# A change to a kernel

A Trainium2 kernel in raw Bass. Each change is traced through the code before it is run; then its result is given, and at the end why.

## The inputs

From the reference program:

~~~python
D_MODEL = 1024
BATCH = 1
SEQ = 512
DEPTH = 2
N_MIXERS = 2
N_RWKV_LAYERS = (DEPTH + 1) // 2
N_ATTN_LAYERS = DEPTH // 2
RWKV_HEAD_SIZE = 64
RWKV_HEADS = D_MODEL // RWKV_HEAD_SIZE
RWKV_DECAY_LORA = max(32, int(round(1.8 * D_MODEL ** 0.5 / 32)) * 32)
RWKV_AAA_LORA = max(32, int(round(1.8 * D_MODEL ** 0.5 / 32)) * 32)
RWKV_MV_LORA = max(32, int(round(1.3 * D_MODEL ** 0.5 / 32)) * 32)
RWKV_GATE_LORA = max(32, int(round(0.6 * D_MODEL ** 0.8 / 32)) * 32)
RWKV_LN_EPS = 64e-5
ATTN_HEAD_DIM = 64
ATTN_HEADS = D_MODEL // ATTN_HEAD_DIM
DILATION_PAIRS = ((128, 1), (512, 4), (2048, 16))
N_GROUPS = len(DILATION_PAIRS)
BAND_BLOCK = max(w // d for w, d in DILATION_PAIRS)
NUM_BUCKETS = 32
MAX_DISTANCE = max(w for w, _ in DILATION_PAIRS)
NEG_INF = -1e30
D_FF = -(-8 * D_MODEL // (3 * 256)) * 256
RMS_EPS = 1e-6
kernel_name = "hybrid_rwkv7_dilated_attn_trunk"
~~~

The reference program's inputs, by name, type and shape:

~~~text
x: float32 [1, 512, 1024]
mix_norm: float32 [2, 1024]
ffn_norm: float32 [2, 1024]
ffn_w_in: float32 [2, 1024, 5632]
ffn_w_out: float32 [2, 2816, 1024]
rwkv_mu: float32 [1, 6, 1024]
rwkv_w_rkv: float32 [1, 3, 1024, 1024]
rwkv_w0: float32 [1, 1024]
rwkv_w1: float32 [1, 1024, 64]
rwkv_w2: float32 [1, 64, 1024]
rwkv_a0: float32 [1, 1024]
rwkv_a1: float32 [1, 1024, 64]
rwkv_a2: float32 [1, 64, 1024]
rwkv_v0: float32 [0, 1024]
rwkv_v1: float32 [0, 1024, 32]
rwkv_v2: float32 [0, 32, 1024]
rwkv_g1: float32 [1, 1024, 160]
rwkv_g2: float32 [1, 160, 1024]
rwkv_k_k: float32 [1, 1024]
rwkv_k_a: float32 [1, 1024]
rwkv_r_k: float32 [1, 1024]
rwkv_ln_w: float32 [1, 1024]
rwkv_ln_b: float32 [1, 1024]
rwkv_w_o: float32 [1, 1024, 1024]
attn_w_qkv: float32 [1, 1024, 9216]
attn_q_gain: float32 [1, 3, 64]
attn_k_gain: float32 [1, 3, 64]
attn_w_o: float32 [1, 1024, 1024]
rel_bias: float32 [32, 48]
~~~

## The kernel

This version passes the check below. Parts that the changes do not touch are left out, as marked.

~~~python
import math
from contextlib import ExitStack
import numpy as np
import concourse.bass as bass
from concourse import mybir
F32 = mybir.dt.float32
F32R = mybir.dt.float32r
ALU = mybir.AluOpType
ACT = mybir.ActivationFunctionType
P = 128
S = 512
D = 1024
KC = D // P
HD = 64
NHP = D // P
NT = S // P
CH = 64
NCH = S // CH
F = 2816
FC = F // P
# ... lines 21 to 24 left out
RAW = 2
PAN = 3
LEAD = PAN - 1
VECS = ["mix0", "ffn0", "mix1", "ffn1", "mu0", "mu1", "mu2", "mu3", "mu4", "mu5",
        "w0", "a0", "k_k", "k_a", "r_k", "ln_w", "ln_b"]
PAN_K, PAN_V, PAN_R, PAN_WA, PAN_G = 0, 2, 3, 11, 12
# ... lines 31 to 50 stand in the diff
N_LEV = 6
C_HALF = C_LEV + (N_LEV - 1) * CH
C_RESET = C_HALF + CH
C_OH = C_RESET + 512
N_CONST = C_OH + 3 * 384
def shape_constants():
    c = np.zeros((P, N_CONST), np.float32)
    i = np.arange(P)
    same = lambda m: (i[:, None] // m) == (i[None, :] // m)
    c[:, C_ID:C_ID + P] = np.eye(P)
# ... lines 61 to 63 left out
    row, col = (i % CH)[:, None], np.arange(CH)[None, :]
# ... lines 65 to 77 left out
    for g in range(3):
# ... lines 79 to 89 left out
        at = C_OH + g * 384
# ... lines 91 to 98 left out
O_RAW = 0
O_WHI = O_RAW + RAW * 1024
O_WLO = O_WHI + PAN * 1024
O_CON = O_WLO + PAN * 1024
O_PV = O_CON + 512
N_PV = len(VECS) * KC + 6 + 5
O_SM = O_PV + 160
O_RSTD = O_SM + 96
O_X = O_RSTD + S
O_A = O_X + KC * S
O_B = O_A + 2 * KC * S
# ... lines 110 to 163 left out
O_FT = O_A + 6 * S
O_XG = O_B
# ... lines 166 to 175 left out
assert O_DW + S <= O_B
# ... lines 177 to 180 left out
O_PT = O_A
O_QH, O_QL, O_HEADR = O_A + 4 * S, O_A + 5 * S, TOTAL - P
N_PT = 4
# ... lines 184 to 190 stand in the diff
            for at, end in zip(cuts, cuts[1:]):
                with ExitStack() as placed:
                    if at:
                        placed.enter_context(nc.sbuf_tensor(f"before_{name}{at}", [P, at], dtype))
                    seen.append((at, end, placed.enter_context(nc.sbuf_tensor(f"{name}{at}", [P, end - at], dtype))))
            return seen
        def window(seen, off, n, lo, hi):
            for at, end, tensor in seen:
                if at <= off < end:
# ... lines 200 to 202 left out
        banks = [ctx.enter_context(nc.psum_tensor(f"bank{i}", [P, 512], F32)) for i in range(8)]
# ... lines 204 to 210 left out
        def f(off, n=S, lo=0, hi=P):
            return window(as_f32, off, n, lo, hi)
        def r(off, n=S, lo=0, hi=P):
            return window(as_f32r, off, n, lo, hi)
        def rf(off, n=S, lo=0, hi=P):
            return r(off, n, lo, hi).bitcast(F32)
        def con(c, n=P, lo=0, hi=P):
            return f(O_CON + c, n, lo, hi)
        def vec(name, k, lo=0, hi=P):
            return f(O_PV + VECS.index(name) * KC + k, 1, lo, hi)
        def kol(c, lo=0, hi=P):
            return f(O_PV + c, 1, lo, hi)
        def xk(k):
            return f(O_X + k * S)
# ... lines 225 to 242 left out
        def proj_of_key(hp):
            return 2 * hp - 3
        def proj_of_value(hp):
            return 2 * hp - 2
        T_WO0 = PAN_PROJ
        T_IN0 = T_WO0 + KC
        T_OUT0 = T_IN0 + 2 * FC
        T_QKV = T_OUT0 + KC
        T_WO1 = T_QKV + 9 * NHP
# ... lines 252 to 267 stand in the diff
        SIDE = {0: [("w", 1), ("kk", 1), ("b_tr", 0), ("bonus", 1), ("akv", 0), ("mean", -1), ("var", -1),
                    ("first", 1), ("bsc", 1), ("ksc", 1), ("g", -1)],
                1: [("a", 1), ("v_tr", 0), ("a_tr", 0), ("k_tr", 0), ("akv", 0), ("first", 1), ("bsc", 1), ("ksc", 1)]}
        SIDE_TURN = {b: {use: n for n, use in enumerate(each_iteration(SIDE[b]))} for b in SIDE}
        def side_read(eng, b, name, hp):
            eng.wait_ge(s[f"bank{b}_free"], SIDE_TURN[b][name, hp] + 1)
        def projected(eng):
            for b in range(2):
                eng.wait_ge(s[f"tile_free{b}"], (T_WO0 + 1 - b) // 2)
# ... lines 277 to 283 left out
        def att_step(b, name, hp):
# ... lines 285 to 290 left out
            base = lambda it: 8 + 10 * (it - 1) if it else 0
            if name == "lse":
                return base(hp + 1) + (8 if hp < NHP - 1 else 1)
            if name == 8:
                return base(hp + 1)
            return base(hp) + (name + 1 + (name == 7) if hp else name)
        def att_read(eng, b, name, hp):
            eng.wait_ge(s[f"bank{b}_free"], att_turn(b, name, hp) + 1)
        NORM_ACC = [O_TMP + 2 * S] + [x + 5 * S for x in NORM_TMP]
        def p_of(t):
# ... lines 301 to 307 stand in the diff
                return PAN_QKV + t - T_QKV
            return PAN_OUT1 + (FC * (t - T_OUT1 + 1) - 1) // 8
        def full(eng, t):
            eng.wait_ge(s["dense"], TILE_AT[t])
        def freed(t):
            return s[f"tile_free{t % 2}"]
        block = ctx.enter_context(nc.Block())
        @block.sync
        def _(sp):
            for k in range(KC):
                sp.dma_start(hk(k), xT[k * P:(k + 1) * P, :]).then_inc(s[f"x_in{k}"], 16)
                if k == 0:
                    sp.dma_start(con(C_ONES), const[:, C_ONES:C_ONES + P]).then_inc(s["ones_in"], 16)
                if k == 1:
                    sp.dma_start(f(O_PV, N_PV), pvec).then_inc(s["vec_in"], 16)
            def panel(p):
                if p >= RAW and is_split(p - RAW):
                    sp.wait_ge(s["w_lo"], split_of(p - RAW) + 1)
                elif p >= RAW:
                    sp.wait_ge(s["dense"], PANEL_AT[p - RAW])
                sp.dma_start(f(O_RAW + p % RAW * 1024, 1024), stream[p]).then_inc(s[f"w_raw{p % RAW}"], 16)
            for p in range(PAN_PROJ + RAW):
                panel(p)
                if p == 1:
                    sp.dma_start(f(O_OH, 3 * 384, 0, 33), const[0:33, C_OH:C_OH + 3 * 384]).then_inc(s["oh_in"], 16)
                    sp.dma_start(f(O_REL, 48, 0, 33), rel33).then_inc(s["oh_in"], 16)
                    sp.dma_start(con(C_ID), const[:, C_ID:C_ID + P]).then_inc(s["con_in"], 16)
                    sp.dma_start(con(C_HEAD, 2 * P), const[:, C_HEAD:C_HEAD + 2 * P]).then_inc(s["con_in"], 16)
            full(sp, T_WO0 - 1)
            sp.dma_start(f(O_CM, N_CM), const[:, C_SCORE:C_OH]).then_inc(s["mask_in"], 16)
            def gate_weights(hp):
                if hp >= 2:
                    sp.wait_ge(s["a_ps"], hp - 1)
                sp.dma_start(f(O_LWA + hp % 2 * 2 * P, 2 * P).rearrange("p (l n) -> p l n", l=2),
                             lora_out[:, 0:2, hp * P:(hp + 1) * P]).then_inc(s[f"lwa_in{hp % 2}"], 16)
            def output_gate_weights(hp):
                if hp >= 2:
                    sp.wait_ge(s["g_ps"], hp - 1)
                sp.dma_start(f(O_LWG + hp % 2 * 2 * P, 2 * P).rearrange("p (l n) -> p l n", l=2),
                             lora_out[:, 2:4, hp * P:(hp + 1) * P]).then_inc(s[f"lwg_in{hp % 2}"], 16)
# ... lines 348 to 351 left out
            sp.wait_ge(s["bias_dma"], 48)
            for g in range(3):
                rows = bias_rows[g * 16 * 384:(g + 1) * 16 * 384]
                copies = bias_copies[g * 16 * P * 384:(g + 1) * 16 * P * 384]
                sp.dma_start(copies.rearrange("(h i u) -> h i u", h=16, i=P),
                             bass.AP(tensor=rows.tensor, offset=g * 16 * 384, ap=[[384, 16], [0, P], [1, 384]]))\
                    .then_inc(s["bias_rep"], 16)
            for k in range(-1, NHP - 1):
                if k + 3 < NHP:
                    gate_weights(k + 3)
                for p in (PAN_PROJ + 2 * (k + 2), PAN_PROJ + 2 * (k + 2) + 1):
                    if p < PAN_WO0 + RAW:
                        panel(p)
                if k >= 1:
                    output_gate_weights(k + 1)
# ... lines 367 to 372 stand in the diff
                if 0 <= hp < NHP and i in (7, 8):
                    h = i - 7
                    if hp == 0 and h == 0:
                        sp.wait_ge(s["bias_rep"], 48)
                        sp.wait_ge(s["hd_lo"], FC)
                        full(sp, T_QKV - 1)
                    if hp:
                        att_read(sp, 2 + h, (h, 3), hp - 1)
                    for g, at, width in ((0, 0, 2 * P), (1, 2 * P, P), (2, 3 * P, P)):
                        src = bass.AP(tensor=bias_copies.tensor, offset=(g * 16 + 2 * hp + h) * P * 384 + P - 1,
                                      ap=[[383, P], [1, width]])
                        sp.dma_start(f(O_BIAS + h * S + at, width), src).then_inc(s[f"bias_in{h}"], 16)
            out_k = out.rearrange("(k p) t -> k p t", p=P)
            for m in range(KC):
                sp.wait_ge(freed(T_OUT1 + m), (T_OUT1 + m) // 2 + 1)
                sp.dma_start(out_k[m], xk(m)).then_inc(s["out_done"], 16)
            sp.wait_ge(s["out_done"], 16 * KC)
        @block.tensor
        def _(pe):
            def mm(out, lhsT, rhs, start=True, stop=True):
                return nc.tensor.matmul(out, lhsT, rhs, start=start, stop=stop, skip_group_check=True)
# ... lines 394 to 402 stand in the diff
                    if j == 0 or col == 0:
                        pe.wait_ge(s["w_lo"], q + 1)
                    if gate:
                        pe.wait_ge(s[gate], gate0 + j + 1)
                    w_hi = r(O_WHI + q % PAN * 1024 + col * P, P)
                    w_lo = r(O_WLO + q % PAN * 1024 + col * P, P)
                    mm(bank[:, :], w_hi, rhs_hi(j), j == 0, False)
                    mm(bank[:, :], w_hi, rhs_lo(j), False, False)
                    last = mm(bank[:, :], w_lo, rhs_hi(j), False, j == chunks - 1)
                    if col == 7 or j == chunks - 1:
                        last.then_inc(s["dense"], 1)
            def norm_sum(n):
                pe.wait_ge(s["sq_sum"], KC * n)
                pe.wait_ge(s["ln_norm"], n)
                mm(NORM_SUM[:, :], con(C_ONES), f(NORM_ACC[n])).then_inc(s["norm_ps"], 1)
# ... lines 418 to 421 left out
            def raw(p, c):
                return f(O_RAW + p % RAW * 1024 + c * P, P)
            def plain(t, mixed, gate):
                if t >= 2:
                    pe.wait_ge(freed(t), t // 2)
                pe.wait_ge(s[f"w_raw{t % RAW}"], 16 * (t // RAW + 1))
# ... lines 428 to 430 left out
                last.then_inc(s["dense"], 1)
            def decay_and_gate(t):
                pe.wait_ge(freed(t), t // 2)
                pe.wait_ge(s[f"w_raw{t % RAW}"], 16 * (t // RAW + 1))
# ... lines 435 to 440 left out
                last.then_inc(s["dense"], 1)
# ... lines 442 to 448 left out
            for t in range(PAN_R, PAN_WA):
                product(t, 8 * t, lambda c: mix_hi(0, c), lambda c: mix_lo(0, c), KC,
                        "mix_lo" if t == PAN_R else None)
            decay_and_gate(PAN_WA)
# ... lines 453 to 459 stand in the diff
                p = PAN_PROJ + n
                if c == 0:
                    pe.wait_ge(s[f"w_raw{p % RAW}"], 16 * (p // RAW + 1))
                    if n:
                        pe.wait_ge(s["proj_sb"], n)
                mixed = O_MIXK if n % 2 else O_MIXV
                last = mm(banks[6][:, :], raw(p, c), f(mixed + c * S), c == 0, c == KC - 1)
                if c == KC - 1:
                    last.then_inc(s["dense"], 1)
            def fill(b, name, hp):
                if SIDE_TURN[b][name, hp]:
                    pe.wait_ge(s[f"bank{b}_free"], SIDE_TURN[b][name, hp])
# ... lines 472 to 490 left out
            def value_flip(hp):
                fill(1, "v_tr", hp)
                if hp:
                    pe.wait_ge(s["proj_sb"], proj_of_value(hp) + 1)
# ... lines 495 to 652 left out
            def walk(hp, c):
# ... lines 654 to 662 left out
                at = P + (c - 1) * CH if c < NCH - 1 else 0
# ... lines 664 to 686 left out
            for k in range(-1, NHP + 1):
# ... lines 688 to 761 left out
                if after:
                    k_scores(k + 1)
                project(k, 14)
# ... lines 765 to 780 stand in the diff
                            lambda c: r(O_HD + (FC + c) * S), FC, "hd_lo" if m == 0 else None, FC * n)
            feed_forward(0, T_IN0, PAN_IN0, T_OUT0, PAN_OUT0)
            def qkv(hp, g, kind):
                return O_QN + (hp % 2 * 6 + g * 2 + kind) * S
            def fill_att(b, name, hp):
                if att_turn(b, name, hp):
                    pe.wait_ge(s[f"bank{b}_free"], att_turn(b, name, hp))
            def projection_aux(hp, i):
                g, kind = divmod(i, 3)
# ... lines 790 to 797 left out
                else:
                    pe.wait_ge(freed(T_QKV + 9 * hp + i), (T_QKV + 9 * hp + i) // 2 + 1)
# ... lines 800 to 897 left out
            feed_forward(1, T_IN1, PAN_IN1, T_OUT1, PAN_OUT1)
        @block.scalar
        def _(act):
# ... lines 901 to 903 left out
                nc.scalar.preload_act_table_set("natural_log_exp_and_others")
            def split_high(panel):
                while ahead[0] < N_SPLIT and panel_of(ahead[0]) <= panel:
# ... lines 907 to 913 stand in the diff
                    ahead[0] += 1
            def rsqrt_norm(n):
                if n:
# ... lines 917 to 920 left out
                A(f(O_RSTD), NORM_SUM[:, :], ACT.Ln, bias=kol(K_EPS), scale=1.0 / D).then_inc(s["ln_norm"], 1)
                act.wait_ge(s["ln_norm"], n + 1)
                A(f(O_RSTD), f(O_RSTD), ACT.Exp, scale=-0.5).then_inc(s["rstd"], 1)
            def round_mixed(i):
                act.wait_ge(s["mix_t"], i + 1)
                A(mix_hi(*divmod(i, KC)), f(O_TMP + i % N_TMP * S), ACT.Copy).then_inc(s["mix_hi"], 1)
# ... lines 927 to 934 left out
            for k in range(KC):
# ... lines 936 to 938 left out
                A(f(O_XX + k * S), hk(k), ACT.Identity, scale=f(O_SM + 48 + k, 1)).then_inc(s["h_part"], 1)
            def take(t, off, func=ACT.Copy):
                full(act, t)
                A(f(off), banks[t % 2][:, :], func).then_inc(freed(t), 1)
            take(PAN_K, O_KIN)
            take(PAN_K + 1, O_KIN + S)
            for g in range(3):
                act.wait_ge(s["bias_ps"], g + 1)
                A(f(O_E + g * 384, 384, 0, 16), banks[2 + g][0:16, 0:384], ACT.Copy).then_inc(s["bias_sb"], 1)
# ... lines 948 to 961 left out
            for t in range(PAN_R, PAN_PROJ):
# ... lines 963 to 965 left out
                if t == PAN_WA:
                    full(act, t)
                    A(f(O_TW, S, 0, LORA), banks[t % 2][0:LORA, :], ACT.Tanh)
                    A(f(O_TA, S, LORA, P), banks[t % 2][LORA:P, :], ACT.Copy).then_inc(freed(t), 1)
                else:
                    take(t, *OUT[t])
            def side(b, ready, out, func=ACT.Copy, in_=None, **kw):
                act.wait_ge(*ready)
                return A(out, banks[b][:, :] if in_ is None else in_, func, **kw).then_inc(s[f"bank{b}_free"], 1)
            def half(off, e, n=S):
                return f(off, n, CH * e, CH * (e + 1))
            def key_squares(hp):
                if hp:
                    act.wait_ge(s["bonus_ps"], hp)
                if hp >= 2:
                    act.wait_ge(s["proj_sb"], proj_of_key(hp) + 1)
                A(f(O_Q1), kin(hp), ACT.Square, scale=vec("k_k", hp)).then_inc(s["kk_sq"], 1)
# ... lines 983 to 988 left out
            def key_norm(hp):
                side_read(act, 0, "kk", hp)
                A(f(O_RN), f(O_RN), ACT.Ln, scale=65536.0).then_inc(s["kk_ln"], 1)
                act.wait_ge(s["kk_ln"], hp + 1)
                A(f(O_RN), f(O_RN), ACT.Exp, scale=-0.5, bias=kol(K_KKB)).then_inc(s["kk_rs"], 1)
            def decays(hp):
                act.wait_ge(s["cc"], hp + 1)
                if hp:
                    act.wait_ge(s["ar_a"], hp)
                    act.wait_ge(s["scale"], hp)
# ... lines 999 to 1003 left out
                A(bc(f(O_SM, NCH), (1, NCH), (1, 1)), mid, ACT.Exp, scale=-KAPPA).then_inc(s["ep"], 1)
            def decays_back(hp):
                if hp:
                    act.wait_ge(s["bt"], hp)
                A(f(O_EM), f(O_CC), ACT.Exp, scale=KAPPA).then_inc(s["em"], 1)
# ... lines 1009 to 1022 left out
            def keep_inverse(hp, n):
                act.wait_ge(s["u_ps"], (N_LEV - 1) * hp + n)
                lo, hi = (0, P) if n < N_LEV - 1 else (0, CH)
                A(f(O_TU + hp % 2 * 2 * S, S, lo, hi), banks[4][lo:hi, :], ACT.Copy).then_inc(s["u0_sb"], 1)
            def keep_solution(hp):
                act.wait_ge(s["z_ps"], hp + 1)
                for e in range(2):
                    A(half(O_PQ + S, e), banks[4 + e][CH * e:CH * (e + 1), :], ACT.Copy).then_inc(s["z1_sb"], 1)
# ... lines 1031 to 1042 left out
            def keep_readout(hp):
                act.wait_ge(s["ry_ps"], hp + 1)
                for e in (1, 0):
                    if e == 0:
                        act.wait_ge(s["r2_sb"], 2 * hp + 1)
                    A(bc(f(O_Y + e * CH, S - e * CH), (P, NT), (1, CH)),
                      banks[4 + e][:, 4 * CH:8 * CH].rearrange("p (q i) -> p q i", q=NT), ACT.Copy)\
                        .then_inc(s["y0_sb"], 1)
# ... lines 1051 to 1053 left out
            def deviation(hp):
# ... lines 1055 to 1058 left out
                A(f(O_RS), f(O_RS), ACT.Exp, scale=-0.5).then_inc(s["y_rs"], 1)
            def keep_projected_key(hp):
                n = proj_of_key(hp)
                act.wait_ge(s["dense"], PANEL_AT[PAN_PROJ + n])
                act.wait_ge(s["kk"], hp - 1)
                act.wait_ge(s["kp"], hp - 1)
                A(kin(hp), banks[6][:, :], ACT.Copy).then_inc(s["proj_sb"], 1)
            def keep_projected_value(hp):
                n = proj_of_value(hp)
                act.wait_ge(s["dense"], PANEL_AT[PAN_PROJ + n])
                if hp >= 2:
# ... lines 1070 to 1079 stand in the diff
            for k in range(-1, NHP + 1):
                here, after, before = 0 <= k < NHP, k + 1 < NHP, k >= 1
                if after:
# ... lines 1083 to 1113 left out
                if before:
                    deviation(k - 1)
                if here:
# ... lines 1117 to 1133 stand in the diff
                split_high(p_of(t0 + KC) + LEAD)
                rsqrt_norm(n + 1)
            def feed_forward(n, t_in, t_out):
                for i in range(FC):
                    split_high(p_of(t_in + 2 * i) + LEAD)
                    act.wait_ge(freed(t_in + 2 * i), (t_in + 2 * i) // 2 + 1)
                    A(f(O_FT + (2 + i % 2) * S), f(O_FT + i % 2 * S), ACT.Silu).then_inc(s["silu"], 1)
                    split_high(p_of(t_in + 2 * i + 1) + LEAD)
                    act.wait_ge(s["hd"], FC * n + i + 1)
                    A(r(O_HD + i * S), f(O_FT + (6 + i % 2) * S), ACT.Copy).then_inc(s["hd_hi"], 1)
# ... lines 1144 to 1146 left out
            def free(ins, b):
                ins.then_inc(s[f"bank{b}_free"], 1)
            def squares(hp, i):
                g, kind = divmod(i, 3)
                if kind < 2:
                    n, t = 6 * hp + 2 * g + kind, T_QKV + 9 * hp + i
                    act.wait_ge(freed(t), t // 2 + 1)
# ... lines 1154 to 1159 left out
                    A(r(O_QH), f(O_QQ), ACT.Copy).then_inc(s["q_sq_hi"], 1)
            def projection_aux(hp, i):
                g, kind = divmod(i, 3)
                act.wait_ge(s["aux_ps"], 9 * hp + i + 1)
                if kind < 2:
# ... lines 1165 to 1169 left out
                    A(f(O_QS), f(O_QS), ACT.Exp, scale=-0.5).then_inc(s["q_rs"], 1)
# ... lines 1171 to 1191 left out
            def combine(hp):
                att_read(act, 7, None, hp)
                A(r(O_O + hp * S), f(O_DF), ACT.Copy).then_inc(s["att_hi"], 1)
            A(r(O_HEADR, P), con(C_HEAD), ACT.Copy).then_inc(s["head_r"], 1)
# ... lines 1196 to 1234 left out
        def _(dve):
            V = nc.vector
            TT, STT, TS = V.tensor_tensor, V.scalar_tensor_tensor, V.tensor_scalar
            ahead = [0]
            def split_low(panel):
                while ahead[0] < N_SPLIT and panel_of(ahead[0]) <= panel:
                    q = ahead[0]
                    dve.wait_ge(s["w_hi"], q + 1)
                    TT(r(O_WLO + q % PAN * 1024, 1024), f(O_RAW + panel_of(q) % RAW * 1024, 1024),
                       rf(O_WHI + q % PAN * 1024, 1024), ALU.subtract).then_inc(s["w_lo"], 1)
                    ahead[0] += 1
# ... lines 1246 to 1320 left out
            def unit_key(hp):
# ... lines 1322 to 1324 left out
                STT(f(O_KK), kin(hp), vec("k_k", hp), f(O_RN), ALU.mult, ALU.mult).then_inc(s["kk"], 1)
            def bonus_terms(hp):
                dve.wait_ge(s["kp"], hp + 1)
                dve.wait_ge(s["kk_ps"], hp + 1)
                STT(f(O_Q1), f(O_A + hp * S), vec("r_k", hp), f(O_KS), ALU.mult, ALU.mult).then_inc(s["rk"], 1)
            def scale_at(hp):
                return O_SM + (8, 16, 32)[hp % 3]
            def chunk_scales(hp):
                dve.wait_ge(s["ep"], hp + 1)
                TT(f(scale_at(hp), NCH - 1).rearrange("p (c o) -> p c o", o=1),
                   bc(f(O_EP + CH, NCH * (CH + 1) - CH), (CH + 1, NCH - 1), (1, 1)),
                   f(O_SM + 1, NCH - 1).rearrange("p (c o) -> p c o", o=1), ALU.mult).then_inc(s["scale"], 1)
            def bonus(hp):
# ... lines 1338 to 1340 left out
                if hp:
                    dve.wait_ge(s["proj_sb"], proj_of_value(hp) + 1)
# ... lines 1343 to 1355 left out
            def x_masked(hp, n):
                dve.wait_ge(s["x_ps"], (N_LEV - 1) * hp + n)
                for e in range(2):
                    lev = half(O_CM + C_LEV - C_SCORE + (n - 1) * CH, e, CH)
                    TT(bc(half(O_XI, e), (CH, 8), (1, CH)),
                       banks[2 + e][CH * e:CH * (e + 1), :].rearrange("p (t j) -> p t j", t=8),
                       bc(lev, (0, 8), (1, CH)), ALU.mult).then_inc(s["x_sb"], 1)
# ... lines 1363 to 1383 left out
            def readout(hp):
                dve.wait_ge(s["ry_ps"], hp + 1)
                for e in range(2):
                    if e:
                        dve.wait_ge(s["y0_sb"], 2 * hp + 1)
                    ar = f(O_AR + hp % 2 * 2 * S + P + e * CH, 2 * S - P - e * CH)
                    TT(bc(f(O_R2 + e * CH, S - e * CH), (P, NT), (1, CH)),
                       banks[4 + e][:, 0:4 * CH].rearrange("p (q i) -> p q i", q=NT),
                       bc(ar, (2 * P, NT), (1, CH)), ALU.add).then_inc(s["r2_sb"], 1)
            def walk(hp, c):
                dve.wait_ge(s["s_ps"], 6 * hp + c)
                STT(f(O_HB + c * P, P), banks[7][:, 0:P], f(scale_at(hp) + c, 1),
                    f(O_HB + c * P, P), ALU.mult, ALU.add).then_inc(s["s_sb"], 1)
            def add_states(hp):
                dve.wait_ge(s["y_ps"], hp + 1)
                dve.wait_ge(s["y0_sb"], 2 * (hp + 1))
                n = S - P
                TT(f(O_Y + CH, n), f(O_Y + CH, n), banks[7][:, P:S], ALU.add)
                TT(f(O_Y + CH + n, CH), f(O_Y + CH + n, CH), banks[7][:, 0:CH], ALU.add).then_inc(s["y_sb"], 1)
            def centre(hp):
                dve.wait_ge(s["mean_ps"], hp + 1)
                if hp:
                    side_read(dve, 0, "g", hp - 1)
                free(TT(f(O_YC), f(O_Y), banks[0][:, :], ALU.subtract), 0)
            def gated(hp):
                dve.wait_ge(s["fin"], hp + 1)
# ... lines 1410 to 1415 stand in the diff
                .then_inc(s["one_ka"], 1)
            dve.wait_ge(s["zeroed"], 2)
            for k in range(-1, NHP + 1):
# ... lines 1419 to 1434 left out
                    walk(k - 1, 3)
                if here:
# ... lines 1437 to 1442 stand in the diff
                    x_masked(k, 3)
                if before:
                    walk(k - 1, 5)
                if after:
# ... lines 1447 to 1454 stand in the diff
                    x_masked(k, 4)
                if before:
# ... lines 1457 to 1461 left out
                if before:
                    centre(k - 1)
# ... lines 1464 to 1500 stand in the diff
                split_low(p_of(t0 + KC) + LEAD)
            def feed_forward(n, t_in, t_out):
                def low(i):
                    dve.wait_ge(s["hd_hi"], FC * n + i + 1)
                    TT(r(O_HD + (FC + i) * S), f(O_FT + (6 + i % 2) * S), rf(O_HD + i * S), ALU.subtract)\
                        .then_inc(s["hd_lo"], 1)
                dve.wait_ge(s["rstd"], 2 * n + 2)
                for i in range(FC):
# ... lines 1509 to 1515 stand in the diff
                    TT(f(O_FT + (4 + i % 2) * S), banks[(t + 1) % 2][:, :], f(O_RSTD), ALU.mult)\
                        .then_inc(freed(t + 1), 1)
                    if i:
                        low(i - 1)
                    dve.wait_ge(s["silu"], c)
                    dve.wait_ge(freed(t + 1), (t + 1) // 2 + 1)
# ... lines 1522 to 1528 stand in the diff
            def att_free(ins, b):
                ins.then_inc(s[f"bank{b}_free"], 1)
            def take_projection(hp, i):
                g, kind = divmod(i, 3)
                t = T_QKV + 9 * hp + i
                full(dve, t)
# ... lines 1535 to 1547 left out
                TT(out, in0, in1, ALU.mult).then_inc(freed(t), 1)
            def by_residue(off):
                return bc(f(off), (1, P), (P, 4))
            def norm_projection(hp, i):
                g, kind = divmod(i, 3)
                if kind < 2:
# ... lines 1554 to 1558 left out
                    gain = f(O_SM + 90 + g, 1) if kind == 0 else kol(len(VECS) * KC + 3 + g)
                    if g:
                        STT(by_residue(to), bc(f(O_QR + n % 2 * S), (4, P), (1, 4)), gain,
                            bc(f(O_QS), (4, P), (1, 4)), ALU.mult, ALU.mult).then_inc(s["qk_norm"], 1)
# ... lines 1563 to 1580 left out
            def negate_max(hp, h, half):
                sm = O_SM + 40 * h + 4 * half
                att_read(dve, 2 + h, (h, 2 * half + 1), hp)
                TS(f(sm + 8, 4), f(sm, 4), -1.0, None, ALU.mult).then_inc(s[f"neg_max{h}"], 1)
            def normalize(hp, h, half):
# ... lines 1586 to 1590 left out
                if half:
                    TT(f(sm + 32, 4), f(sm + 8, 4), f(sm + 32, 4), ALU.subtract).then_inc(s[f"lse{h}"], 1)
                else:
                    TT(f(sm + 32, 4), f(sm, 4), f(sm + 32, 4), ALU.add).then_inc(s[f"lse{h}"], 1)
                dve.wait_ge(s["inv_sum"], inv)
                for n in range(4):
                    first = P if n == half == 0 else 0
                    tile = f(O_P + h * 4 * S + (4 * half + n) * 2 * P + first, 2 * P - first)
                    TS(tile, tile, f(sm + 24 + n, 1), None, ALU.mult).then_inc(s[f"probs{h}"], 1)
            def combine(hp):
# ... lines 1601 to 1604 left out
                TT(pr(O_DF), pr(O_OA), ob, ALU.subtract).then_inc(s["o_step"], 1)
                dve.wait_ge(s["o_step"], 2 * hp + 1)
                att_read(dve, 4, "lse", hp)
                TT(f(O_DF), f(O_DF), f(O_DW), ALU.mult).then_inc(s["o_step"], 1)
# ... lines 1609 to 1645 left out
            for m in range(KC):
# ... lines 1647 to 1649 left out
                TT(xk(m), banks[t % 2][:, :], xk(m), ALU.add).then_inc(freed(t), 1)
        @block.gpsimd
        def _(pool):
            TT, TS = nc.gpsimd.tensor_tensor, nc.gpsimd.tensor_scalar
            STT = nc.gpsimd.scalar_tensor_tensor
# ... lines 1655 to 1668 left out
            def gate_key(hp):
# ... lines 1670 to 1672 left out
                TS(f(O_KS), f(O_SA), vec("k_a", hp), f(O_SM + 24 + hp, 1), ALU.mult, ALU.add).then_inc(s["kscale"], 1)
                pool.wait_ge(s["kscale"], hp + 1)
                if hp >= 2:
                    pool.wait_ge(s["proj_sb"], proj_of_key(hp) + 1)
                TT(f(O_KS), f(O_KS), kin(hp), ALU.mult).then_inc(s["kp"], 1)
# ... lines 1678 to 1683 left out
            def scaled_receptance(hp):
# ... lines 1685 to 1687 left out
                TT(ar(hp, 1), by_chunk(O_A + hp * S), ep(1), ALU.mult).then_inc(s["ar_r"], 1)
            def scaled_removal(hp):
                pool.wait_ge(s["kk"], hp + 1)
                TT(ar(hp, 0), by_chunk(O_KK), ep(0), ALU.mult).then_inc(s["ar_a"], 1)
                TT(f(O_SA), f(O_SA), f(O_KK), ALU.mult).then_inc(s["b_vec"], 1)
            def scaled_keys(hp):
# ... lines 1694 to 1698 left out
                TT(f(O_BT + hp % 2 * S), f(O_SA), f(O_EM), ALU.mult).then_inc(s["bt"], 1)
                pool.wait_ge(s["kp"], hp + 1)
                TT(f(O_KT + hp % 2 * S), f(O_KS), f(O_EM), ALU.mult).then_inc(s["kt"], 1)
            def first_units(hp):
                for b in range(2):
                    side_read(pool, b, "first", hp)
                for e in range(2):
                    u = bc(f(O_TU + hp % 2 * 2 * S + e * S), (CH, 8), (1, CH))
                    TT(u, u, bc(unit, (0, 8), (1, CH)), ALU.add).then_inc(s["ui"], 1)
            def b_units(hp):
                for b in range(2):
                    side_read(pool, b, "bsc", hp)
                b = bc(f(O_BU + hp % 2 * 2 * S, 2 * S), (P, 8), (1, CH))
                TT(b, b, bc(unit, (0, 8), (1, CH)), ALU.add).then_inc(s["bi"], 1)
            def finish(hp):
                pool.wait_ge(s["y_rs"], hp + 1)
                side_read(pool, 0, "mean", hp)
                side_read(pool, 0, "bonus", hp)
                TT(f(O_YC), f(O_YC), f(O_RS), ALU.mult).then_inc(s["y_step"], 1)
                pool.wait_ge(s["y_step"], 2 * hp + 1)
# ... lines 1719 to 1727 stand in the diff
                    gate_key(k + 1)
                    centred_decays(k + 1)
                    scaled_receptance(k + 1)
                    scaled_removal(k + 1)
                    scaled_keys(k + 1)
                if before:
                    finish(k - 1)
# ... lines 1735 to 1742 stand in the diff
def kernel(**inputs):
    import concourse.bacc as bacc
    from concourse.bass_utils import run_bass_kernel_spmd as run
    a = {k: np.asarray(v) for k, v in inputs.items()}
    def tiles(w):
        k, m = w.shape
        return w.reshape(k // P, P, m // P, P).transpose(2, 0, 1, 3).reshape(-1, P, P)
    def padded(w, rows, cols):
        out = np.zeros((rows, cols), np.float32)
        out[:w.shape[0], :w.shape[1]] = w
        return out
    w_in = [a["ffn_w_in"][i].reshape(D, 2, FC, P).transpose(0, 2, 1, 3).reshape(D, 2 * F) for i in range(2)]
    qkv = a["attn_w_qkv"][0].reshape(D, 9, NHP, P).transpose(0, 2, 1, 3).reshape(D, 9 * D)
# ... lines 1756 to 1765 stand in the diff
    lora = np.stack([padded(w, P, D) for w in (w2a2, w2a2, g2[:P], g2[P:])], axis=1)
    vecs = [a["mix_norm"][0], a["ffn_norm"][0], a["mix_norm"][1], a["ffn_norm"][1], *a["rwkv_mu"][0],
            a["rwkv_w0"][0], a["rwkv_a0"][0], a["rwkv_k_k"][0], a["rwkv_k_a"][0], a["rwkv_r_k"][0],
            a["rwkv_ln_w"][0], a["rwkv_ln_b"][0]]
    pvec = np.zeros((P, N_PV), np.float32)
    for i, v in enumerate(vecs):
        pvec[:, i * KC:(i + 1) * KC] = v.reshape(KC, P).T
    at = len(vecs) * KC
    for g in range(3):
        pvec[:, at + g] = np.tile(a["attn_q_gain"][0, g], 2)
        pvec[:, at + 3 + g] = np.tile(a["attn_k_gain"][0, g], 2)
# ... lines 1777 to 1783 stand in the diff
    ins = [nc.dram_tensor(k, v.shape, mybir.dt.from_np(v.dtype), kind="ExternalInput").ap() for k, v in arrays.items()]
    out = nc.dram_tensor("outT", (D, S), F32, kind="ExternalOutput").ap()
    trunk(nc, *ins, out)
    got = run(nc, [arrays], core_ids=[0]).results[0]["outT"]
    return np.ascontiguousarray(got.T)[None]
~~~

## The check

Each version is built for the chip and then run in the instruction-level simulator with its race detector on. The run must end, and the outputs must be finite and agree with the reference within bounds. A version can fail by a data race, a semaphore race, a deadlock, NaN or inf, wrong values, a read of memory that it has not written, or a refusal by the build. The simulator fills memory that was never written with NaN and refuses most reads of bytes that still belong to an earlier tile. The race detector takes semaphore waits and drains, with what follows from them, as order. Queue order serves between TensorE's matmuls and transposes, except in the row-tile case below; on another engine it does not order a compute instruction's write after an earlier compute instruction's read, whatever the distance. It also counts as data races, when nothing orders them, two engines on one PSUM bank and 32-partition quadrant, reads included; two matmuls from different row tiles of one tiling mode into one bank and quadrant; and two Pool instructions in which different Q7 cores both read or both write the same 16 partitions, the cores being counted from each operand's start partition. A wait on an engine's compute instruction covers its earlier compute instructions. Most reads of SBUF or PSUM bytes last written under another tensor's name are refused, padding included.

## Change 1, to the kernel above

~~~diff
--- before.py
+++ after.py
@@ -31,20 +31,24 @@
 PAN_PROJ = PAN_G + 2
 N_PROJ = 2 * NHP - 3
 PAN_WO0 = PAN_PROJ + N_PROJ
-PAN_IN0 = PAN_WO0 + KC
+EARLY_WO = [(m, c) for m, n in enumerate((5, 5, 5, 6, 6, 7, 7, 7)) for c in range(n)]
+LAST_WO = [(m, c) for m, n in enumerate((5, 5, 5, 6, 6, 7, 7, 7)) for c in range(n, KC)]
+N_EARLY = len(EARLY_WO) // 8
+assert len(EARLY_WO) == 48 and len(LAST_WO) == 16
+PAN_IN0 = PAN_WO0 + N_EARLY
 PAN_OUT0 = PAN_IN0 + 2 * FC
 PAN_QKV = PAN_OUT0 + FC
 PAN_WO1 = PAN_QKV + 9 * NHP
 PAN_IN1 = PAN_WO1 + KC
 PAN_OUT1 = PAN_IN1 + 2 * FC
 N_PAN = PAN_OUT1 + FC
-N_SPLIT = N_PAN - PAN_R - 1 - N_PROJ
+N_SPLIT = N_PAN - PAN_R - 1 - N_PROJ - N_EARLY
 def is_split(p):
-    return PAN_R <= p < PAN_WA or PAN_G <= p < PAN_PROJ or p >= PAN_WO0
+    return PAN_R <= p < PAN_WA or PAN_G <= p < PAN_PROJ or p >= PAN_IN0
 def split_of(p):
-    return p - PAN_R - (p > PAN_WA) - (N_PROJ if p >= PAN_WO0 else 0)
+    return p - PAN_R - (p > PAN_WA) - (N_PROJ + N_EARLY if p >= PAN_IN0 else 0)
 def panel_of(q):
-    return q + PAN_R + (q >= PAN_WA - PAN_R) + (N_PROJ if q >= PAN_PROJ - PAN_R - 1 else 0)
+    return q + PAN_R + (q >= PAN_WA - PAN_R) + (N_PROJ + N_EARLY if q >= PAN_PROJ - PAN_R - 1 else 0)
 C_ID, C_ONES, C_HEAD, C_MEAN = 0, 128, 256, 384
 C_SCORE, C_FIRST = 512, 640
 C_LEV = 768
@@ -184,7 +188,7 @@
 assert O_P + 8 * S <= TOTAL and O_PT + N_PT * S <= O_QR
 F_CUTS = (0, O_A, O_C1, O_EP, O_VTOK, TOTAL)
 R_CUTS = (0, O_A, O_C1, O_HD + 4 * S, O_HD + 37 * S, TOTAL)
-def trunk(nc, xT, stream, lora_out, pvec, const, rel33, out):
+def trunk(nc, xT, stream, wo_last, lora_out, pvec, const, rel33, out):
     with ExitStack() as ctx:
         def windows(dtype, name, cuts):
             seen = []
@@ -252,16 +256,24 @@
         T_IN1 = T_WO1 + KC
         T_OUT1 = T_IN1 + 2 * FC
         TILE_AT, PANEL_AT, steps = [], [], 0
-        for chunks, tiles in ((KC, T_WO0), (KC, -N_PROJ), (KC, KC + 2 * FC), (FC, KC), (KC, T_OUT1 - T_QKV), (FC, KC)):
+        for chunks, tiles in ((KC, T_WO0), (KC, -N_PROJ - N_EARLY), (1, KC), (KC, 2 * FC), (FC, KC),
+                              (KC, T_OUT1 - T_QKV), (FC, KC)):
             for n in range(chunks * abs(tiles)):
                 if n % 8 == 7 or n % chunks == chunks - 1:
                     steps += 1
-                if n % 8 == 7:
+                if n % 8 == 7 and chunks > 1:
                     PANEL_AT.append(steps)
                 if n % chunks == chunks - 1 and tiles > 0:
                     TILE_AT.append(steps)
         assert len(PANEL_AT) == N_PAN
-        YO_AT = {NHP - 2: [0, 1, 2], NHP - 1: [3, 4, 5], NHP: [6, 7]}
+        EARLY_AT = {NHP - 2: 0, NHP - 1: 15, NHP: 31, NHP + 1: 48}
+        LAST_AT = split_of(PAN_IN0 + 2) % PAN * 1024
+        def early_bank(m):
+            return banks[5 if m == 6 else 6]
+        def bank_of(t):
+            if T_WO0 <= t < T_IN0:
+                return banks[2 + (t - T_WO0) % 3]
+            return banks[5 if t == T_IN0 + 2 else t % 2]
         def each_iteration(uses):
             return [(name, k + ahead) for k in range(-1, NHP + 1) for name, ahead in uses
                     if 0 <= k + ahead < NHP]
@@ -301,7 +313,7 @@
             if t < T_WO0:
                 return t
             if t < T_OUT0:
-                return t + N_PROJ
+                return t - T_IN0 + PAN_IN0
             if t < T_QKV:
                 return PAN_OUT0 + (FC * (t - T_OUT0 + 1) - 1) // 8
             if t < T_OUT1:
@@ -367,6 +379,8 @@
             sp.wait_ge(s["dense"], PANEL_AT[PAN_PROJ + proj_of_value(NHP - 1)])
             for k in range(KC):
                 sp.dma_start(xk(k), xT[k * P:(k + 1) * P, :]).then_inc(s["x_again"], 16)
+            sp.dma_start(f(O_WHI + LAST_AT, 1024), wo_last[0]).then_inc(s["wo_last"], 16)
+            sp.dma_start(f(O_WLO + LAST_AT, 1024), wo_last[1]).then_inc(s["wo_last"], 16)
             for p in range(PAN_WO0 + RAW, N_PAN):
                 panel(p)
                 hp, i = divmod(p - PAN_QKV, 9)
@@ -394,9 +408,9 @@
             def flip(out, in_):
                 return nc.tensor.transpose(out, in_, con(C_ID))
             def product(t, q0, rhs_hi, rhs_lo, chunks, gate=None, gate0=0, part=None):
-                if t >= 2 and part in (None, 0):
+                if t >= 2 and part in (None, 0) and not T_IN0 <= t <= T_IN0 + 2:
                     pe.wait_ge(freed(t), t // 2)
-                bank = banks[t % 2]
+                bank = bank_of(t)
                 for j in range(chunks) if part is None else [part]:
                     p, col = divmod(q0 + j, 8)
                     q = split_of(p)
@@ -453,7 +467,29 @@
             for t in range(PAN_G, PAN_PROJ):
                 product(t, 8 * t, lambda c: mix_hi(1, c), lambda c: mix_lo(1, c), KC,
                         "mix_lo" if t == PAN_G else None, KC)
+            def output_early(k, step):
+                at = EARLY_AT[k] + step
+                last_step = (k, step) == (NHP, 2 * KC - 1)
+                for i in range(at, min(at + 1 + last_step, EARLY_AT[k + 1])):
+                    m, c = EARLY_WO[i]
+                    p, col = divmod(i, 8)
+                    if col == 0:
+                        pe.wait_ge(s[f"w_raw{(PAN_WO0 + p) % RAW}"], 16 * ((PAN_WO0 + p) // RAW + 1))
+                    if c == 0 and m == 0:
+                        pe.wait_ge(s["proj_sb"], N_PROJ)
+                    elif c == 0 and m != 6:
+                        pe.wait_ge(s["wo_part"], min(m, 6))
+                    if m == 0 or (m, c) in ((3, 5), (5, 6)):
+                        side_read(pe, 0, "g", c)
+                    tile_end = i + 1 == len(EARLY_WO) or EARLY_WO[i + 1][0] != m
+                    last = mm(early_bank(m)[:, :], raw(PAN_WO0 + p, col), f(O_A + c * S), c == 0, tile_end)
+                    if col == 7:
+                        last.then_inc(s["dense"], 1)
+                    elif tile_end:
+                        last.then_inc(s["wo_ps"], 1)
             def project(k, step):
+                if k >= NHP - 2:
+                    output_early(k, step)
                 n, c = 2 * (k + 1) + step // KC, step % KC
                 if n >= N_PROJ:
                     return
@@ -765,16 +801,41 @@
                 if before:
                     output_gate(k - 1)
                 project(k, 15)
+            def output_last(m, chunks):
+                for c in chunks:
+                    p, col = divmod(LAST_WO.index((m, c)), 8)
+                    w = (O_WLO if p else O_WHI) + LAST_AT + col * P
+                    last = mm(bank_of(T_WO0 + m)[:, :], f(w, P), f(O_A + c * S),
+                              (m, c - 1) not in LAST_WO, c == KC - 1)
+                    if c == KC - 1:
+                        last.then_inc(s["dense"], 1)
+            def first_pair(c):
+                for t in (T_IN0, T_IN0 + 1):
+                    product(t, 8 * (PAN_IN0 + t - T_IN0), lambda c: r(O_XG + c * S), lambda c: r(O_XG + (KC + c) * S),
+                            KC, "xg_lo", 0, c)
+            pe.wait_ge(s["wo_last"], 32)
+            pe.wait_ge(s["y0_sb"], 2 * NHP)
+            side_read(pe, 0, "g", NHP - 2)
+            for m in range(3):
+                output_last(m, range(5, KC - 1))
             for b in range(2):
                 pe.wait_ge(s[f"bank{b}_free"], len(SIDE_TURN[b]))
             for m in range(KC):
-                product(T_WO0 + m, 8 * (PAN_WO0 + m), lambda c: r(O_A + (KC + c) * S), lambda c: r(O_A + c * S),
-                        KC, "yo_lo" if m == 0 else None)
+                if m >= 3:
+                    pe.wait_ge(freed(T_WO0 + m - 3), (T_WO0 + m - 3) // 2 + 1)
+                    output_last(m, [c for n, c in LAST_WO if n == m])
+                else:
+                    output_last(m, [KC - 1])
+                if m >= 4:
+                    first_pair(m - 4)
+            for c in range(4, KC):
+                first_pair(c)
+            norm_sum(1)
             def feed_forward(n, t_in, pan_in, t_out, pan_out):
-                for i in range(2 * FC):
+                for i in range(2 if n == 0 else 0, 2 * FC):
                     product(t_in + i, 8 * (pan_in + i), lambda c: r(O_XG + c * S), lambda c: r(O_XG + (KC + c) * S),
                             KC, "xg_lo" if i == 0 else None, KC * (2 * n))
-                    if i == 0:
+                    if i == 0 and n:
                         norm_sum(2 * n + 1)
                 for m in range(KC):
                     product(t_out + m, 8 * pan_out + FC * m, lambda c: r(O_HD + c * S),
@@ -907,7 +968,9 @@
                     q = ahead[0]
                     p = panel_of(q)
                     act.wait_ge(s[f"w_raw{p % RAW}"], 16 * (p // RAW + 1))
-                    if q >= PAN:
+                    if p == PAN_IN0 + 2:
+                        full(act, T_IN0 - 1)
+                    elif q >= PAN:
                         act.wait_ge(s["dense"], PANEL_AT[panel_of(q - PAN)])
                     A(r(O_WHI + q % PAN * 1024, 1024), f(O_RAW + p % RAW * 1024, 1024), ACT.Copy)\
                         .then_inc(s["w_hi"], 1)
@@ -1070,10 +1133,6 @@
                     act.wait_ge(s["v_tr"], hp - 1)
                     side_read(act, 0, "bonus", hp - 2)
                 A(f(vin(hp)), banks[6][:, :], ACT.Copy).then_inc(s["proj_sb"], 1)
-            def output_high(hp):
-                act.wait_ge(s["dense"], PANEL_AT[PAN_PROJ + proj_of_key(NHP - 1)])
-                side_read(act, 0, "g", hp)
-                A(r(O_A + (KC + hp) * S), f(O_A + hp * S), ACT.Copy).then_inc(s["yo_hi"], 1)
             projected(act)
             for it in range(2):
                 act.wait_ge(s["zeroed"], it + 1)
@@ -1117,17 +1176,17 @@
                     keep_solution(k)
                     keep_transitions(k)
                     keep_readout(k)
-                for hp in YO_AT.get(k, []):
-                    output_high(hp)
-                if k >= NHP - 2:
-                    split_high(PAN_WO0 + 1)
             def residual(n, t0):
+                gain = ["ffn0", "mix1", "ffn1"][n]
                 for m in range(KC):
-                    split_high(p_of(t0 + m) + LEAD)
+                    if n:
+                        split_high(p_of(t0 + m) + LEAD)
+                    elif m in (0, 2):
+                        split_high(PAN_IN0 + m // 2)
                     i = KC * n + m
                     base = NORM_TMP[n]
-                    act.wait_ge(s["xg_t"], i + 1)
-                    A(r(O_XG + m * S), f(base + i % 2 * S), ACT.Copy).then_inc(s["xg_hi"], 1)
+                    act.wait_ge(freed(t0 + m), (t0 + m) // 2 + 1)
+                    A(r(O_XG + m * S), xk(m), ACT.Identity, scale=vec(gain, m)).then_inc(s["xg_hi"], 1)
                     if i >= 2:
                         act.wait_ge(s["sq_sum"], i - 1)
                     A(f(base + (2 + i % 2) * S), xk(m), ACT.Square).then_inc(s["sq"], 1)
@@ -1410,6 +1469,14 @@
                 dve.wait_ge(s["g_ps"], hp + 1)
                 dve.wait_ge(s["ar_r"], hp + 1)
                 free(TT(f(O_A + hp * S), f(O_YC), banks[0][:, :], ALU.mult), 0)
+            def partial(m):
+                if m == 0:
+                    dve.wait_ge(s["x_again"], 16 * KC)
+                if m == KC - 1:
+                    dve.wait_ge(s["dense"], PANEL_AT[PAN_IN0 - 1])
+                else:
+                    dve.wait_ge(s["wo_ps"], m + 1)
+                TT(xk(m), early_bank(m)[:, :], xk(m), ALU.add).then_inc(s["wo_part"], 1)
             projected(dve)
             dve.wait_ge(s["mask_in"], 16)
             TS(f(O_SM + 24, KC), f(O_PV + VECS.index("k_a") * KC, KC), -1.0, 1.0, ALU.mult, ALU.add)\
@@ -1437,6 +1504,8 @@
                     keep_inverse(k, 2)
                 if before:
                     walk(k - 1, 4)
+                if k == NHP:
+                    partial(5)
                 if after:
                     unit_key(k + 1)
                 if here:
@@ -1447,8 +1516,12 @@
                     bonus_terms(k + 1)
                 if here:
                     keep_inverse(k, 3)
+                if k == NHP - 2:
+                    partial(0)
                 if before:
                     walk(k - 1, 6)
+                if k == NHP - 1:
+                    partial(3)
                 if after:
                     chunk_scales(k + 1)
                 if here:
@@ -1464,37 +1537,45 @@
                 if here:
                     x_masked(k, 5)
                     keep_inverse(k, 5)
+                    if k == NHP - 2:
+                        partial(1)
                     keep_solution(k)
                 if after:
                     first_masks(k + 1)
                 if here:
                     transitions(k)
                     readout(k)
+                if k == NHP - 1:
+                    partial(4)
                 if after:
                     score_masks(k + 1, "bsc", O_BU)
                     score_masks(k + 1, "ksc", O_KU)
+                if k == NHP - 2:
+                    partial(2)
+                if k == NHP:
+                    partial(6)
                 if before:
                     gated(k - 1)
-                if k >= NHP - 2:
-                    split_low(PAN_WO0 + 1)
+                if k == NHP:
+                    partial(7)
             def residual(n, t0):
                 base = NORM_TMP[n]
                 gain = ["ffn0", "mix1", "ffn1"][n]
                 def low(m):
                     i = KC * n + m
                     dve.wait_ge(s["xg_hi"], i + 1)
-                    TT(r(O_XG + (KC + m) * S), f(base + i % 2 * S), rf(O_XG + m * S), ALU.subtract)\
+                    STT(r(O_XG + (KC + m) * S), xk(m), vec(gain, m), rf(O_XG + m * S), ALU.mult, ALU.subtract)\
                         .then_inc(s["xg_lo"], 1)
                     add_squares(KC + i, base + (2 + i % 2) * S, NORM_ACC[n + 1], m == 0)
                 for m in range(KC):
-                    i = KC * n + m
-                    split_low(p_of(t0 + m) + LEAD)
+                    if n:
+                        split_low(p_of(t0 + m) + LEAD)
+                    elif m in (0, 2):
+                        split_low(PAN_IN0 + m // 2)
+                    if n == 0:
+                        dve.wait_ge(s["wo_part"], m + 1)
                     full(dve, t0 + m)
-                    TT(xk(m), banks[(t0 + m) % 2][:, :], xk(m), ALU.add).then_inc(freed(t0 + m), 1)
-                    dve.wait_ge(freed(t0 + m), (t0 + m) // 2 + 1)
-                    if m >= 2:
-                        dve.wait_ge(s["xg_lo"], i - 1)
-                    TS(f(base + i % 2 * S), xk(m), vec(gain, m), None, ALU.mult).then_inc(s["xg_t"], 1)
+                    TT(xk(m), bank_of(t0 + m)[:, :], xk(m), ALU.add).then_inc(freed(t0 + m), 1)
                     if m:
                         low(m - 1)
                 low(KC - 1)
@@ -1509,7 +1590,7 @@
                     t, c = t_in + 2 * i, FC * n + i + 1
                     split_low(p_of(t) + LEAD)
                     full(dve, t)
-                    TT(f(O_FT + i % 2 * S), banks[t % 2][:, :], f(O_RSTD), ALU.mult)\
+                    TT(f(O_FT + i % 2 * S), bank_of(t)[:, :], f(O_RSTD), ALU.mult)\
                         .then_inc(freed(t), 1)
                     split_low(p_of(t + 1) + LEAD)
                     full(dve, t + 1)
@@ -1522,7 +1603,6 @@
                     TT(f(O_FT + (6 + i % 2) * S), f(O_FT + (4 + i % 2) * S), f(O_FT + (2 + i % 2) * S), ALU.mult)\
                         .then_inc(s["hd"], 1)
                 low(FC - 1)
-            dve.wait_ge(s["x_again"], 16 * KC)
             residual(0, T_WO0)
             feed_forward(0, T_IN0, T_OUT0)
             residual(1, T_OUT0)
@@ -1719,9 +1799,6 @@
                 TS(f(O_YC), f(O_YC), vec("ln_w", hp), vec("ln_b", hp), ALU.mult, ALU.add).then_inc(s["y_step"], 1)
                 pool.wait_ge(s["y_step"], 2 * hp + 2)
                 TT(f(O_YC), f(O_YC), f(O_BN + hp % 3 * S), ALU.add).then_inc(s["fin"], 1)
-            def output_low(hp):
-                pool.wait_ge(s["yo_hi"], hp + 1)
-                TT(r(O_A + hp * S), f(O_A + hp * S), rf(O_A + (KC + hp) * S), ALU.subtract).then_inc(s["yo_lo"], 1)
             for k in range(-1, NHP + 1):
                 after, before = k + 1 < NHP, k >= 1
                 if after:
@@ -1735,8 +1812,6 @@
                 if after:
                     first_units(k + 1)
                     b_units(k + 1)
-                for hp in YO_AT.get(k, []):
-                    output_low(hp)
             for n in range(6 * NHP):
                 pool.wait_ge(s["q_sq_hi"], n + 1)
                 TT(r(O_QL), f(O_QQ), rf(O_QH), ALU.subtract).then_inc(s["q_sq_lo"], 1)
@@ -1756,10 +1831,12 @@
     g1 = padded(a["rwkv_g1"][0], D, 2 * P)
     wk, wv = (a["rwkv_w_rkv"][0, i].reshape(D, NHP, P) for i in (1, 2))
     projections = [w for hp in range(1, NHP) for w in (wv[:, hp], wk[:, hp + 1] if hp + 1 < NHP else None)]
+    wo = tiles(a["rwkv_w_o"][0])
+    early, late = ([m * KC + c for m, c in which] for which in (EARLY_WO, LAST_WO))
     parts = [wk[:, 0], wk[:, 1], wv[:, 0], a["rwkv_w_rkv"][0, 0],
-             np.concatenate([a["rwkv_w1"][0], a["rwkv_a1"][0]], axis=1), g1, *projections[:N_PROJ], a["rwkv_w_o"][0], w_in[0],
+             np.concatenate([a["rwkv_w1"][0], a["rwkv_a1"][0]], axis=1), g1, *projections[:N_PROJ], wo[early], w_in[0],
              a["ffn_w_out"][0], qkv, a["attn_w_o"][0], w_in[1], a["ffn_w_out"][1]]
-    stream = np.concatenate([tiles(w) for w in parts])
+    stream = np.concatenate([w if w.ndim == 3 else tiles(w) for w in parts])
     stream = np.ascontiguousarray(stream.reshape(N_PAN, 8, P, P).transpose(0, 2, 1, 3)).reshape(N_PAN, P, 8 * P)
     g2 = a["rwkv_g2"][0]
     w2a2 = np.concatenate([a["rwkv_w2"][0], a["rwkv_a2"][0]], axis=0)
@@ -1777,7 +1854,8 @@
     pvec[:, K_EPS], pvec[:, K_LNEPS], pvec[:, K_KKB] = 1e-6, 64e-5, 8 * math.log(2)
     pvec[:, K_ONE] = 1.0
     arrays = {
-        "xT": np.ascontiguousarray(a["x"][0].T), "stream": stream, "lora_out": lora, "pvec": pvec,
+        "xT": np.ascontiguousarray(a["x"][0].T), "stream": stream,
+        "wo_last": np.ascontiguousarray(wo[late].reshape(2, 8, P, P).transpose(0, 2, 1, 3)).reshape(2, P, 8 * P), "lora_out": lora, "pvec": pvec,
         "const": shape_constants(), "rel33": np.concatenate([a["rel_bias"], np.ones((1, 48), np.float32)]),
     }
     nc = bacc.Bacc("TRN2", target_bir_lowering=False, num_devices=1)
~~~

### Trace

1. The hunks in order.
- Panel constants: wo becomes 48 early blocks in 6 panels and 16 late ones; the split maps skip 13 + 6 panels.
- `trunk`: new input `wo_last`.
- Schedule: `TILE_AT`/`PANEL_AT`, `EARLY_AT`, `LAST_AT`, `early_bank`, `bank_of`, `p_of`.
- SP: two DMAs into slot `LAST_AT` of `O_WHI`/`O_WLO`.
- PE: `product` waits, `output_early`, `output_last`, `first_pair`, moved `norm_sum(1)`.
- ACT: split gate, `output_high` removed, `residual` reads `xk`.
- DVE: `partial(0..7)`, `residual` with STT, `bank_of`.
- Pool: `output_low` removed.
- Host: wo blocks reordered, `wo_last` built.

2. Counts. 5+5+5+6+6+7+7+7 = 48, and 3+3+3+2+2+1+1+1 = 16. PAN_PROJ = 14, N_PROJ = 13, so PAN_WO0 = 27 and PAN_IN0 = 33. Splits are panels 3..10, 12, 13 (q 0..9), then q = 10 is panel 33: `split_of(33)` = 33-3-1-19 = 10, and `panel_of(10)` = 10+3+1+19 = 33. The maps agree.

3. Are `dense` values in issue order? The schedule has 13+6 panel steps, then (1, KC) gives eight TILE_AT steps and no PANEL_AT, then the feed-forward tiles. On PE, project 12 ends at k=5 (n = 12, steps 0..7). Early blocks run at k=6: i 0..14 (step 15 is cut by the limit 15); k=7: 15..30; k=8: 31..45, then 46 and 47 at step 15. `output_last` increments at c = 7 for m = 0..7. `first_pair(0..3)` increments nothing; only c = 7 does, T_IN0 before T_IN0+1. The order matches.

4. `wo_ps`: tile ends fall at i = 4, 9, 14, 20, 26, 33, 40, 47, with columns 4, 1, 6, 4, 2, 1, 0, 7. Only m = 7 ends on column 7, and `partial(7)` waits `PANEL_AT[PAN_IN0 - 1]`. The others wait m+1. No value is skipped.

5. Does each early block read a finished `O_A`? m = 0 does `side_read(pe, 0, "g", c)` for c 0..4; `gated(4)` closes k=5. (3,5) is i = 20, k=7 step 5, after `gated(5)` at the end of k=6. (5,6) is i = 33, k=8 step 2, after `gated(6)`. Both writer and reader use `f(O_A + ...)`, and fp32 SBUF operands match the earlier `plain` matmuls. Every c is covered.

6. Early PSUM banks. m = 0 in bank 6 waits `proj_sb` 13. m = 1..5 wait `wo_part` m, and m = 7 waits 6, which covers `partial(5)`. m = 6 uses bank 5 at i = 34, k=8 step 3, with no wait of its own. Bank 5 was last read by ACT `keep_readout(7)` and DVE `readout(7)`, e = 1. The PE walk of head 7 at k=8 consumes what `r2_sb` announces, but its waits are in the lines left out (654 to 686, 688 to 761). An `r2_sb` wait of 16 there would cover DVE e = 1, which itself waits `y0_sb` 2*7+1 after ACT's bank 5 read. This remains unshown; no printed line contradicts it.

7. Deadlock between PE and DVE? PE at k=6 step 5 waits `wo_part` 1, and `partial(0)` stands on DVE after `keep_inverse(6, 3)`. Later pairs: step 10 against `partial(1)` after `keep_inverse(6, 5)`; k=7 step 0 against `partial(2)`, complete in k=6; step 6 against `partial(3)` after `walk(6, 6)`; step 12 against `partial(4)` after `readout(7)`; k=8 step 10 against `partial(5)` after `walk(7, 4)`. PE's placement of the matching producers is left out. The positions advance consistently with the step numbers. `partial(6)` needs step 9 and precedes `gated(7)`; `partial(7)` follows it, when nothing on PE's early path depends on it. No cycle shows.

8. DMA flow. SP reaches panels 27 and 28 in its loop, then sends x, `wo_last`, and panel 29, which waits `PANEL_AT[27]`. Panel 33 waits `PANEL_AT[31]`, panel 34 `PANEL_AT[32]`; early PE work needs neither. `LAST_AT` is `split_of(35)` = 12, slot 0, previously q = 9 (panel 13), consumed before the `dense` wait of SP. The two loads share one semaphore but PE waits the full 32, and the Trainium skill's DMA page holds data landed at the full count. They are written and read under `f`. q = 12 overwrites the slot only after `full(act, T_IN0 - 1)`; DVE follows through `w_hi`. q = 10 and 11 are slots 1 and 2, clear of it.

9. Late banks. m = 0, 1, 2 use banks 2, 3, 4. `y0_sb` 16 is ACT's bank 4 read, after `r2_sb` 15, which is DVE's bank 4 read and follows its `x_masked` reads. m >= 3 waits `freed(T_WO0 + m - 3)`. Starts: m = 0 starts at c = 5; m = 7 at c = 7 since (7,6) is early. c = 5, 6 wait g of head 6; c = 7 waits all of `bank0_free`. These accumulation groups sit in different banks, so no `first_mm` clears another, the PSUM page's hazard.

10. `first_pair`. T_IN0 = 22 and 23 take banks 0 and 1, freed by the full side counts. T_IN0+2 takes bank 5, without a free wait: its operands follow `xg_lo` 8, hence DVE `partial(6)`. T_IN0+3 waits `freed` 25//2 = 12, tile 23 included; T_IN0+4 waits 13, tile 24 included. DVE reads tile 24 through `bank_of(t)`. PE at m = 4 wants `xg_lo` 1 and `w_lo` of panel 34: DVE does `low(0)` at m = 1 and the split at m = 2, whose tiles are issued. At m = 7, `xg_lo` 4 comes from DVE m = 4, also issued. No circular wait.

11. `residual`. `partial` waits `x_again`; residual waits `wo_part` m+1 before touching `xk(m)`. ACT waits `freed` then writes XG under `r`; DVE's STT waits `xg_hi`, which also orders its own `xk` write before its read. Hi and lo sum to x times gain. The square buffers keep the `sq_sum` wait. `O_FT` overlaps `O_A` chunks 6 and 7, but its first write waits `rstd`, which follows `norm_sum(1)` behind all late matmuls. The bank of `NORM_SUM` is not printed; a clash with bank 5 cannot be tested.

12. Removed `yo_hi`, `yo_lo`, `xg_t` leave no printed waiter. Host block order m*KC+c equals `tiles` order, 48 blocks filling 6 panels, and `wo_last` is [2, P, 1024] to match the slot.

13. No printed line fails. The riskiest access is m = 6 into bank 5, whose order rests on the walk's unseen wait; next is the PE/DVE placement of step 7. The late-bank and slot reuse close on `pe.wait_ge(s["y0_sb"], 2 * NHP)` and `full(act, T_IN0 - 1)`. The forecast is a pass, with a race on bank 5 as the main alternative.

Verdict before the run: it passes the check (chance of passing: 77 in 100).

### Result

The version deadlocked.

~~~text
DeadlockException: Deadlock detected!
simulate(): machine quiescent with 14 timeline(s) still parked — deadlock:
  Core 0: DVE waits for SP, SP waits for PE, PE waits for DVE.
  Core 0: DVE is stuck at I-16344 (EventSemaphore, just before kernel.py:1479): x_again (Sem125) is 0 and must be >= 128. SP I-157 (DMACopy, kernel.py:381) would add 16, but comes 1 instruction after I-155, where SP is stuck; 7 more instructions would add to it.
  Core 0: SP is stuck at I-155 (DMACopy, kernel.py:358): g_ps (Sem124) is 5 and must be >= 6. PE I-5221 (Matmult, kernel.py:407) would add 1, but comes 339 instructions after I-4855, where PE is stuck; 2 more instructions would add to it.
  Core 0: PE is stuck at I-4855 (Matmult, kernel.py:407): wo_part (Sem188) is 0 and must be >= 1. DVE I-16345 (TensorTensor, kernel.py:1479) would add 1, but comes 1 instruction after I-16344
~~~

## Trying a fix

The message names a ring of three. DVE, in `partial(0)` at k=6, needs `x_again` 128 and has 0. SP would send those eight loads of 16, but only after its loop; it stands in the last `output_gate_weights(7)`, which waits `g_ps` 6 and has 5. The sixth is head 5's `output_gate(5)`, between `project(6, 14)` and `project(6, 15)`. PE is at `project(6, 5)`, where m = 1 waits `wo_part` 1 from `partial(0)`. The change moved the `x_again` wait from after the DVE loop into it. The reload must precede that gate load. Its own `dense` wait, the last value projection, is met in k=5, and `panel(28)` already waits the same count. Moving both ahead keeps the early partials. `wo_last` is awaited only after PE's loop and can stay.

~~~diff
--- before.py
+++ after.py
@@ -375,9 +375,10 @@
                     if p < PAN_WO0 + RAW:
                         panel(p)
+                if k == NHP - 2:
+                    sp.wait_ge(s["dense"], PANEL_AT[PAN_PROJ + proj_of_value(NHP - 1)])
+                    for m in range(KC):
+                        sp.dma_start(xk(m), xT[m * P:(m + 1) * P, :]).then_inc(s["x_again"], 16)
                 if k >= 1:
                     output_gate_weights(k + 1)
-            sp.wait_ge(s["dense"], PANEL_AT[PAN_PROJ + proj_of_value(NHP - 1)])
-            for k in range(KC):
-                sp.dma_start(xk(k), xT[k * P:(k + 1) * P, :]).then_inc(s["x_again"], 16)
             sp.dma_start(f(O_WHI + LAST_AT, 1024), wo_last[0]).then_inc(s["wo_last"], 16)
             sp.dma_start(f(O_WLO + LAST_AT, 1024), wo_last[1]).then_inc(s["wo_last"], 16)
~~~

The x loads now need only `g_ps` 5 and a projection finished in k=5, so `partial(0)` can run, PE passes m = 1 and reaches the sixth gate. Panel 29 is first needed in k=7, after that gate. The new risk is a left-out use of the `xk` bytes that only `g_ps` 6 ordered. The later partials and bank 5 for m = 6 have not run yet and may hide a second fault. Chance of passing: 72 in 100.

The patched version passed the check.

The run confirms that sending the x loads before `output_gate_weights(7)` breaks the ring; the later partials and bank 5 passed too (not run on a chip). The patch cures the fault and adds no wait. Head 7's output gate weights now queue behind eight x loads, and `wo_last` stays behind `g_ps` 6. Moving only `output_gate_weights(7)` to just after the x loads would give SP the same order.

## Why change 1 failed

The rule comes from the code: a wait blocks everything later on that queue, so a load stands behind every wait issued before it, related or not. Before the change nothing in the DVE loop needed the reload: its wait stood just before `residual(0, T_WO0)`, and the loads could follow SP's loop. The Trainium skill's page on debugging hangs lists unsatisfiable semaphore waits as a cause of hangs. A chip would hang too (not run).

The trace in hindsight. Step 8 missed the wait that matters. The order in "SP reaches panels 27 and 28 in its loop, then sends x" is right, but the step assumed that SP's loop ends without needing PE's iteration 6, and never ran `output_gate_weights(k + 1)` for the last k, though PE's printed tail places `output_gate(k - 1)` after `project(k, 14)`, nine steps past the stall at step 5.

Step 7 asked about deadlock "between PE and DVE" only. It set step 5 against `partial(0)` but checked only where `partial(0)` stands on DVE, leaving its `x_again` wait out, so "No cycle shows" did not hold once SP is included. Step 13's "No printed line fails" repeats the error.

Steps 6 and 13 suspected bank 5; the patched version keeps those lines and the simulator reports no race there.

To carry over. When a consumer is moved earlier into a loop, check where the DMA that feeds it stands on its issuing queue, and evaluate every wait ahead of it for the last trips, following each one back through all engines.
